# A change to a kernel

A Trainium2 kernel in raw Bass. Each change is traced through the code before it is run; then its result is given, and at the end why.

## The inputs

From the reference program:

~~~python
D_MODEL = 1024
BATCH = 1
SEQ = 512
DEPTH = 1
D_INNER = 2 * D_MODEL
D_ATTN = D_INNER // 2
D_SSM = D_INNER - D_ATTN
SB_HEAD_DIM = 64
SB_HEADS = D_ATTN // SB_HEAD_DIM
SSM_HEAD_DIM = 64
SSM_HEADS = D_SSM // SSM_HEAD_DIM
SSM_GROUPS = 2
SSM_STATE = 128
CONV_WIDTH = 4
SSD_CHUNK = 128
Q_BLOCK = 128
NORM_EPS = 1e-6
D_XBC = D_SSM + 2 * SSM_GROUPS * SSM_STATE
D_PROJ = 4 * D_ATTN + D_XBC + SSM_HEADS + D_SSM
DT_MIN = 1e-3
DT_MAX = 1e-1
DEPTH_2 = 2
ROPE_THETA = 500000.0
D_FF = 4 * D_MODEL
N_EVEN = (DEPTH_2 + 1) // 2
N_ODD = DEPTH_2 // 2
A_HEADS = 8
A_HEAD_DIM = 64
A_WIDTH = A_HEADS * A_HEAD_DIM
A_ROT_DIM = A_HEAD_DIM // 4
IDX_HEADS = 16
IDX_DIM = 64
TOPK_MAX = 256
B_GROUPS = 8
B_GROUP_DIM = 64
B_WIDTH = B_GROUPS * B_GROUP_DIM
CONV_WIDTH_2 = 3
EVEN_COLS = (A_WIDTH, A_WIDTH, A_WIDTH,
             IDX_HEADS * IDX_DIM, IDX_DIM, IDX_HEADS,
             B_WIDTH, B_WIDTH, B_WIDTH)
EVEN_IN_WIDTH = sum(EVEN_COLS)
EVEN_OUT_WIDTH = A_WIDTH + B_WIDTH
def setup_inputs(seed=0):
    out = dict(first_inputs(seed))
    for name, value in second_inputs(seed + 1).items():
        if name != "x":
            out[name + "_2"] = value
    return out
def setup_inputs(seed=0):
    import zlib
    import numpy as np
    out = dict(_drawn_inputs(seed))
    spreads = {}
    factors = {'conv_b': 4.149,
     'norm_mix_post_2': 3.173,
     'norm_ffn_pre_2': 3.345,
     'norm_ffn_post_2': 3.465,
     'odd_q_norm_2': 8.0,
     'odd_kv_norm_2': 4.819}
    for name, (base, spread) in spreads.items():
        noise = np.random.default_rng([zlib.crc32(name.encode()), seed]).standard_normal(out[name].shape)
        drawn = base * np.exp(spread * noise) if base else spread * noise
        out[name] = jnp.asarray(drawn.astype(out[name].dtype))
    for name, factor in factors.items():
        out[name] = (out[name] * factor).astype(out[name].dtype)
    return out
~~~

## The kernel

This version passes the check below. Parts that the changes do not touch are left out, as marked.

~~~python
import math
from contextlib import ExitStack
import concourse.bass as bass
from concourse import mybir
F32 = mybir.dt.float32
F32R = mybir.dt.float32r
I32 = mybir.dt.int32
ACT = mybir.ActivationFunctionType
ALU = mybir.AluOpType
AX = mybir.AxisListType.X
P = 128
SEQ = 512
DM = 1024
TT = SEQ // P
KT = DM // P
UNIT = 2048
# ... lines 17 to 23 left out
HD = 64
# ... lines 25 to 27 left out
A_H = 8
TOPK = 128
C_H = 16
C_QK = 96
C_NOPE = 64
# ... lines 33 to 39 stand in the diff
CLAMP = 20.0
IDX_AT = {1: 0, 2: 256, 3: 640}
def phase_table():
# ... lines 43 to 49 stand in the diff
        ("v2", 2, rounds(1)), ("gates", 6, rounds(3)), ("wo2", 4, rounds(2)), ("mlp0", 32, rounds(24)),
        ("dq", 2, rounds(1)), ("dkv", 2, rounds(1)), ("uq", 3, rounds(3)),
        ("ukv", 2, ([4] * 4, [4, 4, 4, 2])), ("wo3", 4, rounds(2)), ("mlp1", 32, rounds(24)),
    ]
    unit, free, full, table = 0, [0] * 4, [0] * 4, {}
    for name, units, (f, g) in rows:
        table[name] = (unit, list(free), list(full), units)
        unit += units
        free = [a + b for a, b in zip(free, f)]
        full = [a + b for a, b in zip(full, g)]
# ... lines 60 to 66 stand in the diff
    for name, groups, is_split in rows:
        table[name] = (n, split)
        n += groups
        split += groups * is_split
    return table
def build_program(nc, x, c, w_ada, b_ada, norm_in_gain, w_in, conv_w, conv_b, dt_bias, a_log, d_skip,
# ... lines 73 to 76 left out
    PH = phase_table()
# ... lines 78 to 80 left out
    def S(name):
        if name not in sems:
            sems[name] = ctx.enter_context(nc.semaphore(name))
        return sems[name]
    cursor = [(nc.sbuf_base + 63) // 64 * 64]
    place = {}
    def at(name, shape, dtype=F32, offset=None):
        size = 4
        for n in shape[1:]:
            size *= n
        if offset is None:
            offset = cursor[0]
            cursor[0] += (size + 31) // 32 * 32
        place[name] = offset
        return nc.alloc_sbuf_tensor_at(name, shape, dtype, offset=offset)
    wraw = [at(f"wraw{s}", [P, UNIT]) for s in range(2)]
    whi = [at(f"whi{s}", [P, UNIT], F32R) for s in range(2)]
    wlo = [at(f"wlo{s}", [P, UNIT], F32R) for s in range(2)]
    hhi = at("hhi", [P, KT, SEQ], F32R)
    hlo = at("hlo", [P, KT, SEQ], F32R)
    xres = at("xres", [P, TT, DM])
    ident = at("ident", [P, P])
    identr = at("identr", [P, P], F32R)
    ones = at("ones", [P, P])
# ... lines 105 to 119 left out
    rstd = at("rstd", [P, 16, TT])
# ... lines 121 to 125 left out
    cosm = at("cosm", [P, TT, 16])
    sinm = at("sinm", [P, TT, 16])
    row_a = at("row_a", [P, DM])
    row_b = at("row_b", [P, DM])
    A0 = cursor[0]
    KB = 1024
# ... lines 132 to 139 stand in the diff
    pos_f = arena("pos_f", [P, TT], 64.25)
    freq = arena("freq", [P, 24], 64.5)
# ... lines 142 to 148 stand in the diff
    kt = arena("kt", [P, KT, SEQ], 16)
    vo = arena("vo", [P, TT, DM], 32)
    sb_l = arena("sb_l", [P, 1280], 48)
    sb_hi = arena("sb_hi", [P, 1280], 53, F32R)
    sb_lo = arena("sb_lo", [P, 1280], 58, F32R)
# ... lines 154 to 205 left out
    mx3 = arena("mx3", [P, 4, TT], 14)
    den3 = arena("den3", [P, 4, TT], 14.5)
    mix3 = arena("mix3", [P, TT, DM], 27)
    assert A0 + 102 * KB <= nc.sbuf_usable_end, (A0, nc.sbuf_usable_end)
    PDT = ctx.enter_context(nc.psum_tensor("PDT", [P, 4, SEQ], F32))
# ... lines 211 to 224 stand in the diff
    SB_AT = {1: (0, 0), 3: (0, 384), 2: (1, 0), 0: (2, 0)}
    QB_AT = {3: (0, 0), 2: (1, 0), 0: (1, 384), 1: (2, 0)}
    QB_FIRST = {3: 0, 2: 512, 0: 896, 1: 1024}
    def kmajor(w):
        return w.rearrange("(k p) n -> p k n", p=P)
    w_ada_v, w_in_v, w_out_v = kmajor(w_ada[0]), kmajor(w_in[0]), kmajor(w_out[0])
# ... lines 231 to 235 left out
    def wview(t, kn, n):
        return t[:, 0:kn * n].rearrange("p (k n) -> p k n", k=kn)
    def fl(ap):
        return ap.bitcast(F32)
# ... lines 240 to 245 left out
    def dyn(t, i, b):
        return t[:, bass.ds(i * 4 + b, 1), :]
    def phase_done(eng, name):
        names = list(PH)
        after = PH[names[names.index(name) + 1]][1]
        for b in range(4):
            if after[b] > PH[name][1][b]:
                eng.wait_ge(S(f"bank_free{b}"), after[b])
    def full_wait(eng, name, b, r, unit):
        if b < 3:
            eng.wait_ge(S(f"bank_full{b}"), r + (PH[name][2][b] + 1))
        else:
            eng.wait_ge(S("w_used"), unit + 1)
# ... lines 259 to 284 left out
    def _(sp):
        def load(dst, src, sem="params"):
            sp.dma_start(dst, src).then_inc(S(sem), 16)
        def unit(u, par, kn, n, src):
            if not isinstance(u, int) or u >= 2:
                sp.wait_ge(S("w_split"), u - 1)
            sp.dma_start(wview(wraw[par], kn, n), src).then_inc(S(f"w_loaded{par}"), 16)
        def columns(name, w, n_chunks, c0, k0=0):
            u0 = PH[name][0]
            def body(i):
                cc = c0 + i * 512 if isinstance(i, int) else sp.snap(i * 512 + c0)
# ... lines 296 to 300 left out
        def mlp(name, j):
            u0 = PH[name][0]
            def up(i, d):
                cc = i * 1024 + 512 * d if isinstance(i, int) else sp.snap(i * 1024 + 512 * d)
# ... lines 305 to 312 left out
            with sp.Fori(0, 3) as i:
                four(i, 2, up(i, 1))
                four(i, 4, down(i, 0))
                four(i, 6, up(i, 2))
                four(i, 8, down(i, 1))
# ... lines 318 to 342 stand in the diff
        load(prm_a[C_SSG:C_SSG + 8, :], ssm_norm_gain[0].rearrange("(k p) -> k p", p=P))
        load(prm_b[C_QN:C_QN + 3, :], odd_q_norm_2[0].rearrange("(k p) -> k p", p=P))
        load(prm_b[C_KN:C_KN + 2, :], odd_kv_norm_2[0].rearrange("(k p) -> k p", p=P))
        load(prm_b[C_CW2:C_CW2 + 12, :], even_conv_w_2[0].rearrange("j (k p) -> (j k) p", p=P))
        load(small[:, 0:16], dt_bias[0].partition_broadcast(P))
        load(small[:, 16:32], a_log[0].partition_broadcast(P))
# ... lines 349 to 357 stand in the diff
        u0 = PH["dt"][0]
        unit(u0, u0 % 2, 8, 16, w_in_v[:, :, 4 * DM + 1536:4 * DM + 1552])
        columns("z_attn", w_in_v, 2, 3 * DM)
        columns("wout_a", w_out_v, 2, 0)
        columns("wout_s", w_out_v, 2, 0, k0=8)
        sp.wait_ge(S("y_gated"), TT)
        load(xres[:, :, :], x[0].rearrange("(t p) n -> p t n", p=P), "x_again")
        load(row_c[:, :], norm_mix_pre_2[0].partition_broadcast(P), "row_pre")
        columns("qi", w_even_v, 1, 1536)
# ... lines 367 to 373 stand in the diff
        u0 = PH["gates"][0]
        for i, cc in enumerate((2640 + 512, 2640 + 1024, 2640)):
            for h in range(2):
                unit(u0 + 2 * i + h, (u0 + h) % 2, 4, 512, w_even_v[:, 4 * h:4 * h + 4, cc:cc + 512])
        sp.wait_ge(S("first_out"), TT)
        load(row_a[:, :], norm_ffn_post_2[0].partition_broadcast(P), "row_ffn0")
# ... lines 380 to 384 left out
        sp.wait_ge(S("conv2_done"), 4)
        load(row_c[:, :], norm_ffn_pre_2[0].partition_broadcast(P), "row_pre")
        mlp("mlp0", 0)
        sp.wait_ge(S("post_mix0"), TT)
        load(row_b[:, :], norm_mix_post_2[1].partition_broadcast(P), "row_mix1")
        sp.wait_ge(S("ffn0_made"), TT)
# ... lines 391 to 404 left out
        sp.wait_ge(S("tr_read"), TR["lat"][0])
        load(row_c[:, :], norm_ffn_pre_2[1].partition_broadcast(P), "row_pre")
        mlp("mlp1", 1)
        sp.wait_ge(S("post_ffn0"), TT)
        load(row_a[:, :], norm_ffn_post_2[1].partition_broadcast(P), "row_ffn1")
        for t in range(TT):
            sp.wait_ge(S("post_ffn1"), t + 1)
            sp.dma_start(out[0, t * P:(t + 1) * P, :], xres[:, t, :]).then_inc(S("stored"), 16)
        sp.wait_ge(S("stored"), 16 * TT)
    @block.tensor
# ... lines 415 to 421 stand in the diff
            hi, lo = act
            wh, wl = wview(whi[ws], kn, nn), wview(wlo[ws], kn, nn)
            for k in range(kn):
                sth, stl = hi[:, k0 + k, t * P:t * P + P], lo[:, k0 + k, t * P:t * P + P]
                mm(bank, sth, wh[:, k, c0:c0 + n], start=start and k == 0, stop=False)
                mm(bank, sth, wl[:, k, c0:c0 + n], start=False, stop=False)
                last = mm(bank, stl, wh[:, k, c0:c0 + n], start=False, stop=stop and k == kn - 1)
            return last
        def fm(bank, act, k0, ws, f, start, stop):
            hi, lo = act
            wh, wl = wview(whi[ws], 4, 512), wview(wlo[ws], 4, 512)
            for k in range(4):
                sth, stl = wh[:, k, f * P:f * P + P], wl[:, k, f * P:f * P + P]
# ... lines 435 to 438 left out
        def full(last, b):
            last.then_inc(S("w_used" if b == 3 else f"bank_full{b}"), 1)
        def two_units(name, first, r, i, stride, feature_major, n=512):
            u0 = PH[name][0] + first
            for h in range(2):
                unit_wait(i * stride + (u0 + h))
                for b in range(4):
                    if h == 0:
                        bank_wait(name, b, r)
                    if feature_major:
                        last = fm(PD[b], (hhi, hlo), 4 * h, (u0 + h) % 2, b, h == 0, h == 1)
                    else:
                        last = tm(PD[b][:, 0:n], n, (hhi, hlo), k_tile(name, h), (u0 + h) % 2, 4, n, 0, h == 0,
                                  h == 1, b)
                    if h == 1:
                        full(last, b)
                if h == 0:
                    last.then_inc(S("w_used"), 1)
        def chunks(name, n, feature_major):
            loop(pe, n, lambda i: two_units(name, 0, i, i, 2, feature_major))
        def transposes(name, nk, src, first=0):
            for k in range(first, nk):
                n = TR[name][0] + k
                pe.wait_ge(S("tr_read"), max(TR[name][0], n - 3))
                for t in range(TT):
                    last = nc.tensor.transpose(PM[:, k % 4, t * P:t * P + P], src(t, k), ident[:, :])
                last.then_inc(S("tr_done"), 1)
        def tile_transposes(name, first=0, end=TT):
            for n in range(2 * first, 2 * end):
                t, q = n // 2, n % 2
                pe.wait_ge(S(f"{name}_made"), t + 1)
                pe.wait_ge(S("tr_read"), max(TR[name][0], TR[name][0] + n - 3))
# ... lines 471 to 473 left out
                last.then_inc(S("tr_done"), 1)
        def tiles_and_units(tiles, name, n):
            tile_transposes(tiles, 0, 2)
            u0 = PH[name][0]
            for h in range(2):
                for b in range(4):
                    if b == 0:
                        unit_wait(u0 + h)
                    if h == 0:
                        pe.wait_ge(S("tr_read"), TR[tiles][0] + 2 * (b + 1))
                        bank_wait(name, b, 0)
# ... lines 485 to 489 left out
                if h == 0:
                    last.then_inc(S("w_used"), 1)
        def transposed(name, nk):
            pe.wait_ge(S("tr_read"), TR[name][0] + nk)
        def mlp(name, layer):
# ... lines 495 to 497 left out
            def down(par, first, r, i, m):
                pe.wait_ge(S("hidden_ready"), m * 4 + (32 * layer + 4))
                for h in range(2):
                    unit_wait(i * 8 + (u0 + first + h))
                    for b in range(4):
                        bank_wait(name, b, r + h)
# ... lines 504 to 506 left out
            with pe.Fori(0, 3) as i:
                up(2, i * 6 + 1, i)
                down(0, 4, i * 6 + 2, i, i * 2)
                up(6, i * 6 + 4, i)
                down(1, 8, i * 6 + 5, i, i * 2 + 1)
            up(2, 19, 3)
# ... lines 513 to 539 stand in the diff
            for n, blocks in enumerate(SB_CHUNKS):
                if h:
                    pe.wait_ge(S("sb_weights"), 3 * (h - 1) + n + 1)
                for m, (s, c0) in enumerate(blocks):
                    w = SEQ - s * P
                    mm(PM[:, n, c0:c0 + w], kt[p0:p0 + HD, ft, s * P:s * P + P], qt[p0:p0 + HD, ft, s * P:SEQ],
                       start=m == 0, stop=False, skip_group_check=True)
            for n, blocks in enumerate(SB_CHUNKS):
                for s, c0 in blocks:
                    last = mm(PM[:, n, c0:c0 + P], identr[:, :], mask_t[:, :], start=False, stop=False,
                              skip_group_check=True)
                last.then_inc(S("sb_z"), 1)
        def sb_tails(h):
            for n, blocks in enumerate(SB_CHUNKS):
                pe.wait_ge(S("sb_split"), 3 * h + max(n + 1, 2))
                for m, (s, c0) in enumerate(blocks):
                    for j in range(s, TT):
                        cj, cc = SB_AT[j]
# ... lines 558 to 561 left out
                        for part in (sb_hi, sb_lo):
                            last = mm(o, st[:, :], part[:, a:a + w], start=False,
                                      stop=m == len(blocks) - 1 and j == TT - 1 and part is sb_lo,
                                      skip_group_check=True)
                last.then_inc(S("sb_tail"), 1)
        def sb_values(h):
# ... lines 568 to 570 left out
            for t in range(TT):
                for s in range(t + 1):
                    cj, cc = SB_AT[s]
                    a = SB_FIRST[cj] + cc + (t - s) * P
                    last = mm(PM[:, 3, (h % 2) * 256 + t * HD:(h % 2) * 256 + t * HD + HD], sb_w[:, a:a + P],
                              vo[:, s, h * HD:h * HD + HD], start=s == 0, stop=s == t)
# ... lines 577 to 582 stand in the diff
            bank_wait(name, 3, 0)
            wh, wl = wview(whi[u % 2], KT, n), wview(wlo[u % 2], KT, n)
            for k in range(KT):
                mm(PD[3][0:n, :], wh[:, k, :], hhi[:, k, :], start=k == 0, stop=False)
                mm(PD[3][0:n, :], wh[:, k, :], hlo[:, k, :], start=False, stop=False)
                last = mm(PD[3][0:n, :], wl[:, k, :], hhi[:, k, :], start=False, stop=k == KT - 1)
            last.then_inc(S("w_used"), 1)
        def turn_narrow(name, n, bank):
            pe.wait_ge(S("bank_free3"), PH[name][1][3] + 1)
# ... lines 592 to 594 left out
        def piece(name, r, h, b):
# ... lines 596 to 599 left out
            if b == 0:
                unit_wait(u)
            if h == 0:
                bank_wait(name, b, r)
# ... lines 604 to 609 left out
            elif b == 3:
                last.then_inc(S("w_used"), 1)
# ... lines 612 to 640 left out
        mm(PM[:, 3, 128:192], ones[:, :], dts[:, 1, :], start=True, stop=True).then_inc(S("scan_cum"), 1)
# ... lines 642 to 648 left out
        for half in range(2):
            pe.wait_ge(S("y_attn_made"), TT * (half + 1))
# ... lines 651 to 698 left out
        tiles_and_units("mix0", "qi", 512)
# ... lines 700 to 703 left out
        for half in range(2):
# ... lines 705 to 723 left out
        def logits(n, q, k):
            X = PX[n % 2]
            for t in (3, 2, 0, 1):
                b, c0 = QB_AT[t]
# ... lines 728 to 744 left out
        def values(n, pt, v):
            c0 = 256 * (n % 2)
# ... lines 747 to 838 left out
    def _(act):
        def hi(i, base, stride):
            if isinstance(i, int):
                i, base = 0, i * stride + base
                if base >= PH["end"][0]:
                    return
            act.wait_ge(S(f"w_loaded{base % 2}"), i * (8 * stride) + 16 * (base // 2 + 1))
            if base >= 2:
                act.wait_ge(S("w_used"), i * stride + (base - 1))
            nc.scalar.activation(whi[base % 2][:, :], wraw[base % 2][:, :], ACT.Copy).then_inc(S("w_hi"), 1)
        def rounds(name, n, dst=None, func=ACT.Copy, scale=1.0, unrolled=False):
            u0 = PH[name][0]
            def body(i):
                hi(i, u0 + 1, 2)
                hi(i, u0 + 2, 2)
                for b in range(4):
                    if dst is not None:
                        full_wait(act, name, b, i, i * 2 + (u0 + 1))
                        nc.scalar.activation(dst(i, b), PD[b], func, scale=scale).then_inc(S(f"bank_free{b}"), 1)
            if unrolled:
                for i in range(n):
                    body(i)
            else:
                loop(act, n, body)
        def split_tiles(name, nk, gain, k0, after):
            act.wait_ge(S("w_used"), PH[after][0])
            for k in range(nk):
                act.wait_ge(S("tr_done"), TR[name][0] + k + 1)
                nc.scalar.activation(hhi[:, k0 + k, :], PM[:, k % 4, :], ACT.Copy, scale=gain(k))\
                    .then_inc(S("tr_hi"), 1)
        def copy_tiles(name, nk, dst, scale=lambda k: 1.0, func=ACT.Copy, first=0):
# ... lines 870 to 882 left out
        def inverse_rms(s, t, src, d=DM, first_half=False):
            square(src, stat[:, s, t:t + 1])
            act.wait_ge(S("squares"), n_squares[0])
            nc.scalar.activation(stat[:, s, t:t + 1], stat[:, s, t:t + 1], ACT.Ln, scale=1.0 / d,
                                 bias=stat0[:, s, t:t + 1] if first_half else eps[:, :]).then_inc(S("logs"), 1)
# ... lines 888 to 891 left out
        def half_square(s, t, src):
            square(src, stat0[:, s, t:t + 1])
            act.wait_ge(S("squares"), n_squares[0])
            nc.scalar.activation(stat0[:, s, t:t + 1], stat0[:, s, t:t + 1], ACT.Identity, scale=1.0 / DM,
                                 bias=eps[:, :]).then_inc(S("logs"), 1)
            n_logs[0] += 1
        def norm_tiles(s, result, x_ready, name, after, early=None):
            for step, t in NORM_ORDER:
# ... lines 900 to 906 left out
                else:
                    if t == 0:
                        act.wait_ge(S("w_used"), PH[after][0])
                    for q in range(2):
                        n = 2 * t + q
                        act.wait_ge(S("tr_done"), TR[name][0] + n + 1)
# ... lines 913 to 915 left out
        def output_layer(name, s, m):
            u0 = PH[name][0]
            hi(0, u0 + 2, 0)
            for b in range(4):
                full_wait(act, name, b, 0, u0 + 1)
                half_square(s, b, PD[b])
                nc.scalar.activation(m[:, b, 0:512], PD[b], ACT.Copy).then_inc(S(f"bank_free{b}"), 1)
            hi(0, u0 + 3, 0)
            hi(0, u0 + 4, 0)
        def second_half(name):
            def result(t):
                full_wait(act, name, t, 1, PH[name][0] + 3)
                return PD[t]
            return result
        def mlp(name, layer):
            u0 = PH[name][0]
            def up(first, r, i, m):
# ... lines 933 to 935 left out
                def relu(b):
                    full_wait(act, name, b, r, i * 8 + (u0 + first + 1))
                    if b >= 2:
                        act.wait_ge(S("hidden_ready"), base + (b - 1))
                    nc.scalar.activation(mh_r[:, b % 2, :], PD[b], ACT.Relu).then_inc(S(f"bank_free{b}"), 1)
# ... lines 941 to 967 left out
        def mlp_sums(name, s):
            for h in range(2):
                def result(t):
                    act.wait_ge(S(f"bank_free{t}"), PH[name][1][t] + 23 + h)
                    return mixm[:, t, 512 * h:512 * h + 512]
                if h == 0:
                    for t in range(TT):
# ... lines 975 to 991 stand in the diff
            for n in range(3):
                a = slice(SB_FIRST[n], SB_FIRST[n] + SB_WIDE[n])
                act.wait_ge(S("sb_clamped"), 3 * h + n + 1)
                nc.scalar.activation(sb_l[:, a], sb_l[:, a], ACT.Exp).then_inc(S("sb_exp"), 1)
                act.wait_ge(S("sb_exp"), 3 * h + n + 1)
                nc.scalar.activation(sb_l[:, a], sb_l[:, a], ACT.Ln, bias=1.0).then_inc(S("sb_ln"), 1)
            if h:
                act.wait_ge(S("sb_tail"), 3 * h)
            for n in range(3):
                a = slice(SB_FIRST[n], SB_FIRST[n] + SB_WIDE[n])
                act.wait_ge(S("sb_softplus"), 3 * h + n + 1)
                nc.scalar.activation(sb_hi[:, a], sb_l[:, a], ACT.Copy).then_inc(S("sb_high"), 1)
# ... lines 1004 to 1012 left out
        def after_piece(name, r, h, b):
# ... lines 1014 to 1017 left out
            if h == 1 and name != "z_attn":
                full_wait(act, name, b, r, u)
# ... lines 1020 to 1025 left out
                nc.scalar.activation(dst, PD[b], ACT.Copy).then_inc(S(f"bank_free{b}"), 1)
        act.wait_ge(S("angles"), 1)
        nc.scalar.activation(sinall[:, :, :], ang[:, :, :], ACT.Sin).then_inc(S("sines"), 1)
        nc.scalar.activation(ang_s[:, :, :], ang[:, :, :], ACT.Sin, scale=0.5).then_inc(S("sines"), 1)
# ... lines 1030 to 1037 left out
        nc.scalar.activation(dts[:, 0, :], dts[:, 0, :], ACT.Ln, bias=1.0).then_inc(S("dt_ln"), 1)
# ... lines 1039 to 1043 left out
        for ct in range(8, XBC_T):
            if ct == 8:
                act.wait_ge(S("conv_sum"), XBC_T)
            nc.scalar.activation(xbc[:, ct, 0:SEQ], xbc[:, ct, 0:SEQ], ACT.Silu).then_inc(S("conv_done"), 1)
        def turned_scan(first, end):
            copy_tiles("scan", min(end, 8), lambda k: yt[:, :, k * P:k * P + P], func=ACT.Silu, first=first)
            copy_tiles("scan", end, lambda k: b_tm[:, :, (k - 8) * P:(k - 7) * P], first=max(first, 8))
        def scan_gate(t):
            nc.scalar.activation(zs[:, t, :], zs[:, t, :], ACT.Silu).then_inc(S("zs_silu"), 1)
        turned_scan(0, 5)
        for t in range(TT):
            act.wait_ge(S(f"bank_free{t}"), PH["z_attn"][1][t] + 1)
            nc.scalar.activation(za[:, t, 0:512], za[:, t, 0:512], ACT.Silu).then_inc(S("za_silu"), 1)
# ... lines 1057 to 1073 left out
        split_tiles("y_attn", 8, lambda k: col_a[:, C_SBG + k:C_SBG + k + 1], 0, "wout_a")
# ... lines 1075 to 1090 left out
        split_tiles("y_ssm", 8, lambda k: col_a[:, C_SSG + k:C_SSG + k + 1], 0, "wout_s")
# ... lines 1092 to 1130 left out
        def exps(n, p, m, d):
# ... lines 1132 to 1136 left out
            for q, t in enumerate((3, 2, 0, 1)):
                b, c0 = QB_AT[t]
                w = (t + 1) * P
                act.wait_ge(S("att_max"), 4 * n + (1, 3, 3, 4)[q])
                nc.scalar.activation(p[s][:, QB_FIRST[t]:QB_FIRST[t] + w], PX[s][:, b, c0:c0 + w], ACT.Exp, scale=-1.0,
                                     bias=m[:, n % 4, t:t + 1], accum_out=d[:, n % 4, t:t + 1]).then_inc(S("att_exps"), 1)
# ... lines 1143 to 1178 left out
        for n in range(3):
            hi(0, u0 + n + 1, 0)
            for t in range(TT):
                full_wait(act, "uq", t, n, u0 + n)
                nc.scalar.activation(q_tm[:, t, 512 * n:512 * n + 512], PD[t], ACT.Copy)\
                    .then_inc(S(f"bank_free{t}"), 1)
        u0 = PH["ukv"][0]
        for n in range(2):
            hi(0, u0 + n + 1, 0)
            for r in range(2):
                for t in range(TT):
                    if t == 3 and r == 0:
                        act.wait_ge(S("bank_full3"), PH["ukv"][2][3] + n + 1)
                    else:
                        full_wait(act, "ukv", t, 2 * n + r, u0 + n)
# ... lines 1194 to 1196 left out
                    nc.scalar.activation(v3[:, t, h0 * HD:(h0 + 4) * HD].rearrange("p (h d) -> p h d", d=HD),
                                         kv[:, :, 64:128], ACT.Copy).then_inc(S(f"bank_free{t}"), 1)
        def turned_q(h):
            act.wait_ge(S("tr_done"), TR["heads"][0] + 2 * h + 1)
            nc.scalar.activation(qth[h % 2][0:C_QK, :], PDT[0:C_QK, 3, :], ACT.Copy, scale=-C_QK ** -0.5)\
                .then_inc(S("tr_read"), 1)
# ... lines 1203 to 1220 left out
    def _(pool):
# ... lines 1222 to 1237 left out
        g.memset(ident[:, :], 0.0).then_inc(S("filled"), 1)
        g.memset(ones[:, :], 1.0).then_inc(S("filled"), 1)
# ... lines 1240 to 1252 left out
                        pattern=[[-1, P]], channel_multiplier=1)
        g.affine_select(out=mask_t[:, :], in_=scratch[:, :], compare_op=ALU.is_gt, fill=NEG, base=0,
                        pattern=[[1, P]], channel_multiplier=-1)
        g.tensor_copy(neg_one[:, :], scratch1[:, :]).then_inc(S("masks"), 1)
        for j in range(8):
# ... lines 1258 to 1268 stand in the diff
        lo(0, PH["dt"][0] + 1, 0)
        pairs("z_attn", 2)
        pairs("wout_a", 2)
        pairs("wout_s", 2)
        pairs("qi", 1)
# ... lines 1274 to 1305 left out
    def _(dve):
        v = nc.vector
        chained = [0]
        def link(ins):
            chained[0] += 1
            ins.then_inc(S("dve_chain"), 1)
            dve.wait_ge(S("dve_chain"), chained[0])
        def split_tiles(name, nk, gain, k0):
            for k in range(nk):
                dve.wait_ge(S("tr_hi"), TR[name][1] + k + 1)
                v.scalar_tensor_tensor(out=hlo[:, k0 + k, :], in0=PM[:, k % 4, :], scalar=gain(k),
                                       in1=fl(hhi[:, k0 + k, :]), op0=ALU.mult, op1=ALU.subtract)\
                    .then_inc(S("tr_read"), 1)
        def norm_tiles(s, order, first, onto_x, name, row_wait):
            dve.wait_ge(S("row_pre"), row_wait)
            for step, t in order:
# ... lines 1322 to 1331 left out
                else:
                    for q in range(2):
# ... lines 1334 to 1336 left out
                        v.tensor_tensor(hlo[tile_lo], PM[:, n % 4, :].rearrange("p (k c) -> p k c", k=4),
                                        fl(hhi[tile_lo]), ALU.subtract).then_inc(S("tr_read"), 1)
        def rope(view, heads, half, c, s, tmp, sem=None):
            for n, (out, a, b, op) in enumerate(rotation(view, heads, half, c, s, tmp)):
                ins = v.tensor_tensor(out, a, b, op)
                if n == 5 and sem is not None:
# ... lines 1343 to 1377 stand in the diff
                             freq[:, :].unsqueeze(1).to_broadcast([P, TT, 24]), ALU.mult))
        link(v.tensor_scalar(ang_n[:, :, :], ang[:, :, :], 1.0 / (2 * math.pi), ROUNDER, ALU.mult, ALU.add))
        link(v.tensor_scalar(ang_n[:, :, :], ang_n[:, :, :], -ROUNDER, None, ALU.add))
        for part in TWO_PI:
            link(v.scalar_tensor_tensor(out=ang[:, :, :], in0=ang_n[:, :, :], scalar=-part, in1=ang[:, :, :],
                                        op0=ALU.mult, op1=ALU.add))
# ... lines 1384 to 1396 left out
        def narrow_out(name, n):
            dve.wait_ge(S("w_used"), PH[name][0] + 1)
            v.tensor_copy(tall[0:n, :], PD[3][0:n, :]).then_inc(S("bank_free3"), 1)
        def dt_raw():
            dve.wait_ge(S("dt_turned"), 1)
            v.tensor_tensor(dts[:, 5, :].rearrange("p (t h) -> p t h", t=TT),
                            PD[3][:, 0:64].rearrange("p (t h) -> p t h", t=TT),
                            small[:, 0:16].unsqueeze(1).to_broadcast(rows4), ALU.add).then_inc(S("bank_free3"), 1)
            dve.wait_ge(S("bank_free3"), PH["z_attn"][1][3])
            v.tensor_scalar(dts[:, 0, :], dts[:, 5, :], CLAMP, None, ALU.min).then_inc(S("dt_clamped"), 1)
        def convolution(ct):
            acc = conv_acc[:, ct % 2, :]
            dve.wait_ge(S(f"bank_free{ct % 4}"), PH["xbc"][1][ct % 4] + ct // 4 + 1)
# ... lines 1410 to 1413 left out
            col = [col_a[:, C_CW + 12 * j + ct:C_CW + 12 * j + ct + 1] for j in range(4)]
# ... lines 1415 to 1418 left out
            v.scalar_tensor_tensor(out=xbc[:, ct, 0:SEQ], in0=xbc[:, ct, 3:3 + SEQ], scalar=col[3], in1=acc,
                                   op0=ALU.mult, op1=ALU.add).then_inc(S("conv_sum"), 1)
        for h in range(H1):
# ... lines 1422 to 1433 left out
            for n in range(3):
                a = slice(SB_FIRST[n], SB_FIRST[n] + SB_WIDE[n])
                dve.wait_ge(S("sb_high"), 3 * h + n + 1)
                v.tensor_tensor(sb_lo[:, a], sb_l[:, a], fl(sb_hi[:, a]), ALU.subtract).then_inc(S("sb_split"), 1)
# ... lines 1438 to 1444 left out
        for b in range(TT):
            full_wait(dve, "z_attn", b, 0, PH["z_attn"][0] + 1)
            v.tensor_copy(za[:, b, 0:512], PD[b]).then_inc(S(f"bank_free{b}"), 1)
# ... lines 1448 to 1454 left out
        def gated_attention(half):
            for t in range(TT):
# ... lines 1457 to 1460 left out
                cols = slice(512 * half, 512 * half + 512)
# ... lines 1462 to 1482 left out
        split_tiles("y_attn", 8, lambda k: col_a[:, C_SBG + k:C_SBG + k + 1], 0)
# ... lines 1484 to 1486 left out
        for t in range(TT):
# ... lines 1488 to 1496 left out
            for g in range(GROUPS):
                n = 2 * t + g
                cols = slice(g * 512, g * 512 + 512)
# ... lines 1500 to 1531 left out
        split_tiles("y_ssm", 8, lambda k: col_a[:, C_SSG + k:C_SSG + k + 1], 0)
        dve.wait_ge(S("x_again"), 16)
        def add_mix(b, i):
            full_wait(dve, "wout_s", b, i, PH["wout_s"][0] + 2 * i + 1)
            cols = slice(512 * i, 512 * i + 512)
# ... lines 1537 to 1547 left out
        norm_tiles(3, FIRST_ORDER, lambda t: add_mix(t, 1), last_norm, "mix0", 16)
# ... lines 1549 to 1608 left out
        for f in range(4):
            dve.wait_ge(S(f"bank_free{f}"), PH["gates"][1][f] + 2)
            link(v.tensor_tensor(gc[:, f, 2:SEQ + 2], gc[:, f, 2:SEQ + 2], xi[:, f, :], ALU.mult))
            col = [col_b[:, C_CW2 + 4 * j + f:C_CW2 + 4 * j + f + 1] for j in range(3)]
# ... lines 1613 to 1621 left out
        def row_least(n, m, far):
            for q, t in enumerate((3, 2, 0, 1)):
                b, c0 = QB_AT[t]
# ... lines 1625 to 1720 left out
            v.tensor_copy(kth[h % 2][0:C_QK, :], PDT[0:C_QK, 3, :]).then_inc(S("tr_read"), 1)
# ... lines 1722 to 1737 left out
        last = post_norm(13, mixm, row_a, "post_ffn1")
# ... lines 1739 to 1764 left out
~~~

## The check

Each version is built for the chip and then run in the instruction-level simulator with its race detector on. The run must end, and the outputs must be finite and agree with the reference within bounds. A version can fail by a data race, a semaphore race, a deadlock, NaN or inf, wrong values, a read of memory that it has not written, or a refusal by the build. The simulator fills memory that was never written with NaN and refuses most reads of bytes that still belong to an earlier tile. The race detector takes semaphore waits and drains, with what follows from them, as order. Queue order serves between TensorE's matmuls and transposes, except in the row-tile case below; on another engine it does not order a compute instruction's write after an earlier compute instruction's read, whatever the distance. It also counts as data races, when nothing orders them, two engines on one PSUM bank and 32-partition quadrant, reads included; two matmuls from different row tiles of one tiling mode into one bank and quadrant; and two Pool instructions in which different Q7 cores both read or both write the same 16 partitions, the cores being counted from each operand's start partition. A wait on an engine's compute instruction covers its earlier compute instructions. Most reads of SBUF or PSUM bytes last written under another tensor's name are refused, padding included.

## Change 1, to the kernel above

~~~diff
--- before.py
+++ after.py
@@ -33,7 +33,7 @@
 Q_RANK = 384
 KV_RANK = 256
 THETA = 500000.0
-N_PARAMS = 12
+N_PARAMS = 11
 ROUNDER = 1.5 * 2.0 ** 23
 TWO_PI = [6.28125, 1014 / 2.0 ** 19, 2 * math.pi - 6.28125 - 1014 / 2.0 ** 19]
 PI_BELOW = 3.1415925
@@ -43,7 +43,7 @@
     def rounds(n):
         return [n] * 4, [n, n, n, 0]
     rows = [
-        ("ada_ss", 0, ([1] * 4, [0] * 4)), ("ada_g", 0, ([1, 1, 0, 0], [0] * 4)), ("q", 4, rounds(2)), ("k", 4, rounds(2)), ("v", 4, rounds(2)),
+        ("q", 4, rounds(2)), ("k", 4, rounds(2)), ("v", 4, rounds(2)),
         ("xbc", 6, rounds(3)), ("z_ssm", 4, rounds(2)), ("dt", 1, ([0, 0, 0, 2], [0] * 4)),
         ("z_attn", 4, rounds(2)), ("wout_a", 4, rounds(2)),
         ("wout_s", 4, rounds(2)), ("qi", 2, rounds(1)), ("kiw", 1, ([0, 0, 0, 1], [0] * 4)), ("qi2", 2, rounds(1)), ("qk2", 4, rounds(2)),
@@ -60,7 +60,7 @@
     table["end"] = (unit, list(free), list(full), 0)
     return table
 def transpose_table():
-    rows = [("params", 2, 0), ("h", 8, 1), ("scan", 10, 0), ("y_attn", 8, 1), ("y_ssm", 8, 1), ("mix0", 8, 1),
+    rows = [("params", 2, 0), ("scan", 10, 0), ("y_attn", 8, 1), ("y_ssm", 8, 1), ("mix0", 8, 1),
             ("qi", 8, 0), ("ki", 1, 0), ("qk", 8, 0), ("attn", 4, 1), ("ffn0", 8, 1), ("mix1", 8, 1),
             ("cq", 3, 1), ("ckv", 2, 1), ("heads", 2 * C_H, 0), ("lat", 8, 1), ("ffn1", 8, 1)]
     n, split, table = 0, 0, {}
@@ -132,8 +132,10 @@
     def arena(name, shape, kb, dtype=F32):
         return at(name, shape, dtype, offset=A0 + int(kb * KB))
     xn = arena("xn", [P, TT, DM], 0)
-    b_row = arena("b_row", [P, 2 * DM], 40)
-    mod = arena("mod", [P, 2 * DM], 48)
+    xt = arena("xt", [P, KT, SEQ], 32)
+    hf = arena("hf", [P, KT, SEQ], 0)
+    acc = [arena(f"acc{n}", [P, 512], kb) for n, kb in enumerate((16, 18, 20, 22, 56, 58))]
+    prm_c = arena("prm_c", [64, P], 61)
     prm_a = arena("prm_a", [P, P], 60)
     prm_b = arena("prm_b", [32, P], 60.5)
     pos_i = arena("pos_i", [P, TT], 64, I32)
@@ -142,7 +144,9 @@
     ang = arena("ang", [P, TT, 24], 65)
     ang_n = arena("ang_n", [P, TT, 24], 66)
     ang_s = arena("ang_s", [P, TT, 24], 67)
-    silu_c = arena("silu_c", [P, KT, P], 70)
+    silu_c = arena("silu_c", [P, KT], 66.5)
+    colc = arena("colc", [P, 32], 66.625)
+    modc = arena("modc", [P, 2, KT], 66.75)
     gate = arena("gate", [P, DM], 98)
     row_c = arena("row_c", [P, DM], 52)
     qt = arena("qt", [P, KT, SEQ], 0)
@@ -211,14 +215,14 @@
     PM = ctx.enter_context(nc.psum_tensor("PM", [P, 4, SEQ], F32))
     PD = [PDT[:, b, :] for b in range(4)]
     PX = [PM, PDT]
-    ada_places = [place[w] for w in ("whi0", "whi1", "wlo0", "wlo1")]
-    ada_places += [place[w] + half * 8 * KB for w in ("hhi", "hlo") for half in range(2)]
-    ada_places += [A0 + kb * KB for kb in (16, 24, 32, 78)]
-    ADA_SLOTS = [at(f"w_ada{n}", [P, UNIT], offset=o) for n, o in enumerate(ada_places)]
-    ADA_COLUMNS = [DM, DM + 512, 0, 512, 2 * DM, 2 * DM + 512]
-    C_C, C_CW, C_CB, C_SBG, C_SSG = 0, 8, 56, 68, 76
+    ADA_SLOTS = [place["hhi"], place["hhi"] + 8 * KB, place["hlo"], place["hlo"] + 8 * KB]
+    ADA_SLOTS += [A0 + kb * KB for kb in (48, 68, 76, 84)]
+    ADA_SLOTS = [at(f"w_ada{n}", [P, UNIT], offset=o) for n, o in enumerate(ADA_SLOTS)]
+    ADA_COLUMNS = [DM, 0, DM + 512, 512, 2 * DM, 2 * DM + 512]
+    B_SHIFT, B_SCALE, B_GAIN = 0, 8, 24
+    C_CW, C_CB, C_SBG, C_SSG = 0, 48, 60, 68
     C_QN, C_KN, C_CW2 = 0, 3, 5
-    ROWS_A, ROWS_B = 84, 17
+    ROWS_A, ROWS_B = 76, 17
     SB_CHUNKS = [[(1, 0), (3, 384)], [(2, 0)], [(0, 0)]]
     SB_FIRST = [0, 512, 768]
     SB_WIDE = [512, 256, 512]
@@ -318,25 +322,26 @@
             four(3, 2, up(3, 1))
             four(3, 4, down(3, 0))
             four(3, 6, down(3, 1))
-        load(prm_a[C_C:C_C + 8, :], c.rearrange("a (k p) -> (a k) p", p=P), "params_c")
-        def ada(first, end):
-            for n in range(first, end):
-                cc = ADA_COLUMNS[n // 2]
-                load(wview(ADA_SLOTS[n], 4, 512), w_ada_v[:, 4 * (n % 2):4 * (n % 2) + 4, cc:cc + 512],
-                     f"ada_loaded{n}")
-        ada(0, 4)
-        load(b_row[:, :], b_ada[0][0:2 * DM].partition_broadcast(P), "rows_mod")
-        load(row_a[:, :], norm_in_gain[0].partition_broadcast(P), "rows_mod")
-        ada(4, 6)
-        load(xres[:, :, :], x[0].rearrange("(t p) n -> p t n", p=P), "x_loaded")
-        ada(6, 8)
+        load(prm_c[0:8, :], c.rearrange("a (k p) -> (a k) p", p=P), "params_c")
+        load(prm_c[8:32, :], b_ada[0].rearrange("(k p) -> k p", p=P), "params_c")
+        load(prm_c[32:40, :], norm_in_gain[0].rearrange("(k p) -> k p", p=P), "params_c")
+        def ada(n):
+            cc = ADA_COLUMNS[n // 2]
+            load(wview(ADA_SLOTS[n if n < 8 else n - 4], 4, 512), w_ada_v[:, 4 * (n % 2):4 * (n % 2) + 4, cc:cc + 512],
+                 f"ada_loaded{n if n < 8 else n - 4}")
+        def first_unit(h):
+            unit(h, h, 4, 512, w_in_v[:, 4 * h:4 * h + 4, 0:512])
+        for t in range(TT):
+            load(xres[:, t, :], x[0, t * P:(t + 1) * P, :], f"x_loaded{t}")
+        for n in range(3):
+            ada(n)
+        first_unit(0)
+        for n in range(3, 7):
+            ada(n)
+        first_unit(1)
+        ada(7)
         with nc.allow_non_contiguous_dma(reason="512 positions"):
             load(pos_i[:, :], positions_2[0].rearrange("(t p) -> p t", p=P))
-        ada(8, 10)
-        load(row_b[:, :], b_ada[0][2 * DM:3 * DM].partition_broadcast(P))
-        ada(10, 12)
-        for h in range(2):
-            unit(h, h, 4, 512, w_in_v[:, 4 * h:4 * h + 4, 0:512])
         load(prm_a[C_CW:C_CW + 48, :], conv_w[0].rearrange("j (k p) -> (j k) p", p=P))
         load(prm_a[C_CB:C_CB + 12, :], conv_b[0].rearrange("(k p) -> k p", p=P))
         load(prm_a[C_SBG:C_SBG + 8, :], sb_norm_gain[0].rearrange("(k p) -> k p", p=P))
@@ -349,9 +354,14 @@
         load(small[:, 32:48], d_skip[0].partition_broadcast(P))
         for h in range(2):
             unit(2 + h, h, 4, 512, w_in_v[:, 4 * h:4 * h + 4, 512:1024])
+        sp.wait_ge(S("pe_pieces"), 3)
+        ada(8)
+        for n in range(9, 12):
+            sp.wait_ge(S("dve_pieces"), n - 6)
+            ada(n)
+        load(row_b[:, :], b_ada[0][2 * DM:3 * DM].partition_broadcast(P), "row_gate")
         columns("k", w_in_v, 2, DM)
         columns("v", w_in_v, 2, 2 * DM)
-        sp.wait_ge(S("h_made"), TT)
         load(row_a[:, :], norm_f_gain.partition_broadcast(P), "row_f")
         columns("xbc", w_in_v, 3, 4 * DM)
         columns("z_ssm", w_in_v, 2, 4 * DM + 1552)
@@ -367,7 +377,7 @@
         u0 = PH["kiw"][0]
         unit(u0, u0 % 2, 8, 80, w_even_v[:, :, 2560:2640])
         columns("qi2", w_even_v, 1, 2048)
-        phase_done(sp, "ada_g")
+        sp.wait_ge(S("gate_made"), 2)
         load(row_b[:, :], norm_mix_post_2[0].partition_broadcast(P), "row_mix0")
         columns("qk2", w_even_v, 2, 0)
         columns("v2", w_even_v, 1, DM)
@@ -415,7 +425,8 @@
     def _(pe):
         mm = nc.tensor.matmul
         def bank_wait(name, b, r):
-            pe.wait_ge(S(f"bank_free{b}"), r + PH[name][1][b])
+            if name != "q" or r:
+                pe.wait_ge(S(f"bank_free{b}"), r + PH[name][1][b])
         def unit_wait(u):
             pe.wait_ge(S("w_split"), u + 1)
         def tm(bank, n, act, k0, ws, kn, nn, c0, start, stop, t):
@@ -513,27 +524,72 @@
             down(0, 4, 20, 3, 6)
             down(1, 6, 22, 3, 7)
         pe.wait_ge(S("masks"), 1)
-        pe.wait_ge(S("params_c"), 16)
-        nc.tensor.transpose(PM[:, 3, 0:8], prm_a[0:8, :], ident[0:8, 0:8]).then_inc(S("tr_done"), 1)
+        pe.wait_ge(S("params_c"), 48)
+        nc.tensor.transpose(PM[:, 3, 0:40], prm_c[0:40, :], ident[0:40, 0:40]).then_inc(S("tr_done"), 1)
+        def turn_x(t):
+            pe.wait_ge(S("xn_made"), t + 1)
+            for q in range(2):
+                if t >= 2:
+                    pe.wait_ge(S(f"xt_read{q}"), t - 1)
+                bank = PD[2 * (t % 2) + q]
+                for k in range(4):
+                    last = nc.tensor.transpose(bank[:, k * P:k * P + P], xn[:, t, (4 * q + k) * P:(4 * q + k + 1) * P],
+                                               ident[:, :])
+                last.then_inc(S("xt_turned"), 1)
+        def weigh(n, bank, col, fresh):
+            pe.wait_ge(S(f"ada_loaded{n}"), 16)
+            w = wview(ADA_SLOTS[n], 4, 512)
+            for j in range(4):
+                for k in range(4):
+                    last = mm(PM[:, bank, col + j:col + j + 1], w[:, k, j * P:j * P + P], silu_c[:, k:k + 1],
+                              start=fresh and j == 0 and k == 0, stop=False, skip_group_check=True)
+            last.then_inc(S("pe_pieces"), 1)
+        def total(chunk, bank, col, fresh, made):
+            pe.wait_ge(S("dve_pieces"), made)
+            for j in range(4):
+                last = mm(PM[:, bank, col + j:col + j + 1], acc[chunk][:, j * P:j * P + P], ones[:, 0:1],
+                          start=fresh and j == 0, stop=True, skip_group_check=True)
+            return last
+        turn_x(0)
         pe.wait_ge(S("c_ready"), 1)
-        for n in range(12):
-            j = n // 2
-            pe.wait_ge(S(f"ada_loaded{n}"), 16)
-            if n in (8, 10):
-                bank_wait("ada_g", j - 4, 0)
-            w = wview(ADA_SLOTS[n], 4, 512)
-            for k in range(4):
-                last = mm(PD[j % 4], silu_c[:, 4 * (n % 2) + k, :], w[:, k, :], start=n % 2 == 0 and k == 0,
-                          stop=n % 2 == 1 and k == 3)
-            last.then_inc(S("ada_used"), 1)
+        weigh(0, 0, 0, True)
+        turn_x(1)
+        turn_x(2)
+        turn_x(3)
+        weigh(2, 0, 4, False)
+        total(0, 0, 0, False, 1)
+        total(1, 0, 4, False, 2).then_inc(S("mod_sum"), 1)
+        weigh(4, 1, 0, True)
+        def first_half(h):
+            unit_wait(h)
+            if h == 0:
+                pe.wait_ge(S("xt_read0"), TT)
+                pe.wait_ge(S("xt_read1"), TT)
+            for f in range(4):
+                wh, wl = wview(whi[h], 4, 512), wview(wlo[h], 4, 512)
+                for k in range(4):
+                    if f == 0:
+                        pe.wait_ge(S("h_made"), 4 * h + k + 1)
+                    sth, stl = wh[:, k, f * P:f * P + P], wl[:, k, f * P:f * P + P]
+                    mm(PD[f], sth, hhi[:, 4 * h + k, :], start=h == 0 and k == 0, stop=False)
+                    mm(PD[f], sth, hlo[:, 4 * h + k, :], start=False, stop=False)
+                    last = mm(PD[f], stl, hhi[:, 4 * h + k, :], start=False, stop=h == 1 and k == 3)
+                if h == 1:
+                    full(last, f)
+            if h == 0:
+                last.then_inc(S("w_used"), 1)
+        first_half(0)
+        total(2, 1, 0, False, 3)
+        total(3, 1, 4, False, 5).then_inc(S("mod_sum"), 1)
+        first_half(1)
+        two_units("q", 2, 1, 0, 2, True)
         pe.wait_ge(S("params"), 16 * N_PARAMS)
         nc.tensor.transpose(PM[:, 2, 0:ROWS_A], prm_a[0:ROWS_A, :], ident[0:ROWS_A, 0:ROWS_A])
         nc.tensor.transpose(PM[:, 2, P:P + ROWS_B], prm_b[0:ROWS_B, :], ident[0:ROWS_B, 0:ROWS_B]).then_inc(S("tr_done"), 1)
-        pe.wait_ge(S("h_made"), TT)
-        transposes("h", 8, lambda t, k: xn[:, t, k * P:k * P + P])
-        transposed("h", 8)
-        chunks("q", 2, True)
         chunks("k", 2, True)
+        for i in range(2):
+            pe.wait_ge(S("dve_pieces"), 7 + 2 * i)
+            mm(PM[:, i, :], ones[:, :], acc[4 + i][:, :], start=True, stop=True).then_inc(S("gate_sum"), 1)
         chunks("v", 2, False)
         def sb_scores(h):
             p0, ft = HD * (h % 2), h // 2
@@ -577,6 +633,8 @@
             last.then_inc(S("sb_pv"), 1)
         for name in ("q", "k", "v"):
             phase_done(pe, name)
+        pe.wait_ge(S("tr_read"), 2)
+        pe.wait_ge(S("gate_made"), 2)
         def narrow(name, n):
             u = PH[name][0]
             unit_wait(u)
@@ -975,17 +1033,36 @@
                         half_square(s, t, result(t))
             return result
         act.wait_ge(S("tr_done"), 1)
-        nc.scalar.activation(silu_c[:, :, :], PM[:, 3, 0:8].unsqueeze(2).to_broadcast([P, KT, P]), ACT.Silu)\
-            .then_inc(S("c_ready"), 1)
+        nc.scalar.activation(silu_c[:, :], PM[:, 3, 0:8], ACT.Silu).then_inc(S("c_ready"), 1)
         nc.scalar.preload_act_table_set("natural_log_exp_and_others")
-        act.wait_ge(S("x_loaded"), 16)
         act.wait_ge(S("filled"), 5)
+        def turned_x(t):
+            act.wait_ge(S("xt_turned"), 2 * t + 1)
+            nc.scalar.activation(xt[:, 0:4, t * P:t * P + P], PD[2 * (t % 2)].rearrange("p (k c) -> p k c", k=4),
+                                 ACT.Copy).then_inc(S("xt_read0"), 1)
         for t in range(TT):
+            act.wait_ge(S(f"x_loaded{t}"), 16)
             inverse_rms(0, t, xres[:, t, :])
-        act.wait_ge(S("ada_used"), 2)
+            if t:
+                turned_x(t - 1)
+        turned_x(TT - 1)
+        def modulated(half):
+            act.wait_ge(S("mod_made"), half + 1)
+            act.wait_ge(S(f"xt_read{half}"), TT)
+            for k in range(4 * half, 4 * half + 4):
+                nc.scalar.activation(hhi[:, k, :], xt[:, k, :], ACT.Identity, scale=modc[:, 0, k:k + 1],
+                                     bias=modc[:, 1, k:k + 1]).then_inc(S("h_hi"), 1)
         hi(0, 0, 0)
-        split_tiles("h", 8, lambda k: 1.0, 0, "ada_ss")
-        rounds("q", 2, lambda i, b: dyn(qt, i, b), scale=HD ** -0.5, unrolled=True)
+        modulated(0)
+        hi(0, 1, 0)
+        modulated(1)
+        for r in range(2):
+            for u in ((2,), (3, 4))[r]:
+                hi(0, u, 0)
+            for b in range(4):
+                full_wait(act, "q", b, r, 2 * r + 1)
+                nc.scalar.activation(qt[:, 4 * r + b, :], PD[b], ACT.Copy, scale=HD ** -0.5)\
+                    .then_inc(S(f"bank_free{b}"), 1)
         rounds("k", 2, lambda i, b: dyn(kt, i, b))
         rounds("v", 2, lambda i, b: vo[:, b, bass.ds(i * 512, 512)])
         def sb_head(h):
@@ -1258,11 +1335,11 @@
             g.memset(freq[:, j:j + 1], THETA ** (-2.0 * j / 16))
         for j in range(16):
             g.memset(freq[:, 8 + j:9 + j], THETA ** (-2.0 * j / 32)).then_inc(S("freqs"), 1)
-        pool.wait_ge(S("ada_used"), 4)
         lo(0, 0, 0)
         pairs("q", 2)
         pairs("k", 2)
         pairs("v", 2)
+        pool.wait_ge(S("gate_made"), 2)
         g.memset(xbc[:, :, 0:3], 0.0).then_inc(S("pads"), 1)
         pairs("xbc", 3)
         pairs("z_ssm", 2)
@@ -1343,35 +1420,68 @@
                     ins.then_inc(sem, 1)
                 elif n in (3, 5):
                     link(ins)
-        for j, c0 in enumerate((DM, DM + 512, 0, 512)):
-            dve.wait_ge(S("ada_used"), 2 * j + 2)
-            if j == 0:
-                dve.wait_ge(S("rows_mod"), 32)
-            v.tensor_tensor(mod[:, c0:c0 + 512], PD[j], b_row[:, c0:c0 + 512], ALU.add).then_inc(S(f"bank_free{j}"), 1)
-            if j == 3:
-                dve.wait_ge(S("bank_free3"), 1)
-            if j < 2:
-                dve.wait_ge(S(f"bank_free{j}"), 1)
-                link(v.scalar_tensor_tensor(out=mod[:, c0:c0 + 512], in0=mod[:, c0:c0 + 512], scalar=1.0,
-                                            in1=row_a[:, c0 - DM:c0 - DM + 512], op0=ALU.add, op1=ALU.mult))
-            if j == 1:
-                for t in range(TT):
-                    dve.wait_ge(S("rms0"), t + 1)
-                    v.scalar_tensor_tensor(out=xn[:, t, :], in0=xres[:, t, :], scalar=rstd[:, 0, t:t + 1],
-                                           in1=mod[:, DM:2 * DM], op0=ALU.mult, op1=ALU.mult)\
-                        .then_inc(S("h_scaled"), 1)
+        dve.wait_ge(S("c_ready"), 1)
+        link(v.tensor_copy(colc[:, :], PM[:, 3, 8:40]))
+        def turned_x(t):
+            dve.wait_ge(S("xt_turned"), 2 * t + 2)
+            v.tensor_copy(xt[:, 4:8, t * P:t * P + P], PD[2 * (t % 2) + 1].rearrange("p (k c) -> p k c", k=4))\
+                .then_inc(S("xt_read1"), 1)
+        def weigh(n, fresh):
+            dve.wait_ge(S(f"ada_loaded{n if n < 8 else n - 4}"), 16 if n < 8 else 32)
+            w, a = wview(ADA_SLOTS[n if n < 8 else n - 4], 4, 512), acc[n // 2][:, :]
+            for k in range(4):
+                col = silu_c[:, 4 * (n % 2) + k:4 * (n % 2) + k + 1]
+                if fresh and k == 0:
+                    op = v.tensor_scalar(a, w[:, k, :], col, None, ALU.mult)
+                else:
+                    op = v.scalar_tensor_tensor(out=a, in0=w[:, k, :], scalar=col, in1=a, op0=ALU.mult, op1=ALU.add)
+                if k < 3:
+                    link(op)
+            op.then_inc(S("dve_pieces"), 1)
+        def modulation(half):
+            cols = slice(4 * half, 4 * half + 4)
+            dve.wait_ge(S("mod_sum"), half + 1)
+            v.tensor_tensor(modc[:, 1, cols], PM[:, half, 4:8], colc[:, B_SHIFT + 4 * half:B_SHIFT + 4 * half + 4], ALU.add)
+            link(v.tensor_tensor(modc[:, 0, cols], PM[:, half, 0:4], colc[:, B_SCALE + 4 * half:B_SCALE + 4 * half + 4],
+                                 ALU.add))
+            v.scalar_tensor_tensor(out=modc[:, 0, cols], in0=modc[:, 0, cols], scalar=1.0,
+                                   in1=colc[:, B_GAIN + 4 * half:B_GAIN + 4 * half + 4], op0=ALU.add, op1=ALU.mult)\
+                .then_inc(S("mod_made"), 1)
+            dve.wait_ge(S("mod_made"), half + 1)
+            dve.wait_ge(S(f"xt_read{half}"), TT)
+            for k in range(4 * half, 4 * half + 4):
+                link(v.tensor_scalar(hf[:, k, :], xt[:, k, :], modc[:, 0, k:k + 1], modc[:, 1, k:k + 1], ALU.mult,
+                                     ALU.add))
+                dve.wait_ge(S("h_hi"), k + 1)
+                v.tensor_tensor(hlo[:, k, :], hf[:, k, :], fl(hhi[:, k, :]), ALU.subtract).then_inc(S("h_made"), 1)
         for t in range(TT):
-            dve.wait_ge(S("h_scaled"), t + 1)
-            v.tensor_tensor(xn[:, t, :], xn[:, t, :], mod[:, 0:DM], ALU.add).then_inc(S("h_made"), 1)
-        dve.wait_ge(S("params"), 16 * N_PARAMS)
-        for j in range(2):
-            dve.wait_ge(S("ada_used"), 8 + 2 * j + 2)
-            v.tensor_tensor(gate[:, 512 * j:512 * j + 512], PD[j], row_b[:, 512 * j:512 * j + 512], ALU.add)\
-                .then_inc(S(f"bank_free{j}"), 1)
+            dve.wait_ge(S("rms0"), t + 1)
+            v.tensor_scalar(xn[:, t, :], xres[:, t, :], rstd[:, 0, t:t + 1], None, ALU.mult).then_inc(S("xn_made"), 1)
+            if t:
+                turned_x(t - 1)
+        turned_x(TT - 1)
+        dve.wait_ge(S("c_ready"), 1)
+        weigh(1, True)
+        weigh(3, True)
+        modulation(0)
+        weigh(5, True)
+        weigh(6, True)
+        dve.wait_ge(S("dve_pieces"), 4)
+        weigh(7, False)
+        modulation(1)
+        for n in range(8, 12):
+            if n % 2:
+                dve.wait_ge(S("dve_pieces"), n - 3)
+            weigh(n, n % 2 == 0)
         dve.wait_ge(S("tr_done"), 2)
         v.tensor_copy(col_a[:, 0:ROWS_A], PM[:, 2, 0:ROWS_A]).then_inc(S("tr_read"), 1)
         v.tensor_copy(col_b[:, 0:ROWS_B], PM[:, 2, P:P + ROWS_B]).then_inc(S("tr_read"), 1)
-        split_tiles("h", 8, lambda k: 1.0, 0)
+        dve.wait_ge(S("row_gate"), 16)
+        dve.wait_ge(S("params"), 16 * N_PARAMS)
+        for i in range(2):
+            dve.wait_ge(S("gate_sum"), i + 1)
+            v.tensor_tensor(gate[:, 512 * i:512 * i + 512], PM[:, i, :], row_b[:, 512 * i:512 * i + 512], ALU.add)\
+                .then_inc(S("gate_made"), 1)
         dve.wait_ge(S("freqs"), 16)
         link(v.tensor_copy(pos_f[:, :], pos_i[:, :]))
         link(v.tensor_tensor(ang[:, :, :], pos_f[:, :].unsqueeze(2).to_broadcast([P, TT, 24]),
~~~

### Trace

1. Hunks in order.
 - `N_PARAMS` becomes 11. The rows `ada_ss`, `ada_g` and `h` leave the phase and transpose tables.
 - Arena: `xt` at 32, `hf` at 0, six `acc` tiles (16, 18, 20, 22, 56, 58), `prm_c` at 61, small `silu_c`, `colc`, `modc`.
 - Eight ADA slots: halves of `hhi` and `hlo`, then 48, 68, 76, 84 KB. `C_*` offsets drop by 8.
 - SP: `prm_c` rows, `x_loaded{t}`, reordered `ada`, slots 4 to 7 reloaded, `row_b` on `row_gate`.
 - PE: `turn_x`, `weigh`, `total`, `first_half`, gate sums, two waits after `v`.
 - ACT: `turned_x`, `modulated`, unrolled `q`. Pool: `ada_used` wait replaced by a `gate_made` wait. DVE: new prologue.

2. Counts. `params` loads are now `pos_i`, four rows into `prm_a`, three into `prm_b`, three into `small`: 11. `params_c` has three loads, 48. `ROWS_A`: 48+12+8+8 = 76, matching offsets 0, 48, 60, 68.

3. Space.
 - `acc0` to `acc3` fill 16–24 and `xt` 32–48. Slot 4 is 48–56, `acc4`/`acc5` 56–60, `prm_a` 60–60.5, `prm_b` 60.5–61, `prm_c` 61–61.5.
 - `ang_n` ends at 66.375; `silu_c` takes 32 B at 66.5, `colc` 128 B at 66.625, `modc` 64 B at 66.75, `ang_s` starts at 67.
 - Slots 5 to 7 are 68–92 and `gate` starts at 98. The places of `scratch` and other early tiles are left out.

4. Does `hf` overwrite `xn` too early? `hf[:, 0:4]` covers 0–8 KB, which is `xn` tiles 0 and 1. `xt_read0` at 4 follows PE's q=0 transposes of t=3, so tiles 0 and 1 are finished. Half 1 covers tiles 2 and 3 and waits `xt_read1` at 4, after the last transpose.

5. PD banks in `turn_x`. t=0 uses banks 0, 1; t=1 uses 2, 3; t=2 reuses 0, 1 after `xt_read{q}` ≥ 1; t=3 waits 2. ACT reads the even bank at `xt_turned` 2t+1 and DVE the odd one at 2t+2. `first_half(0)` waits both counts at 4, which replaces the skipped `bank_wait` of `q`.

6. PM bank 0. `weigh(0,0,0,True)` starts once and clears the bank's bits; columns 1 to 3, and 4 to 7 in `weigh(2)`, find clear bits and overwrite, then accumulate. The Trainium skill's PSUM page gives exactly that for one `first_mm` per bank with disjoint columns. `total` adds `acc` against `ones[:, 0:1]`. Bank 1 repeats this; shift columns 4 to 7 are written first by `total(3)` with clear bits, correct because DVE weighs both 6 and 7 into `acc[3]`.

7. Could DVE read bank 0 while PE writes it? `modulation(0)` waits `mod_sum` 1, after which PE moves to bank 1. Bank 0 is next written by the gate sum, behind `dve_pieces` 7, after both modulations. Bank 3 is read by ACT, then by DVE after `c_ready`. The two readers are ordered.

8. `dve_pieces`: pieces 1, 3, 5, 6, 7, 8, 9, 10, 11 yield values 1 to 9. Totals wait 1, 2, 3, 5; gate sums 7 and 9. DVE waits 4 before `weigh(7)`, 6 before 9, 8 before 11, each being the producing half. Links order the in-place k steps.

9. Slot reuse. `ada(8)` into slot 4 waits `pe_pieces` 3, the end of `weigh(4)`. `ada(9..11)` wait `dve_pieces` 3, 4, 5, the readers of slots 5, 6, 7. The second load of each slot semaphore follows the consumer's wait at 16, so 16 and 32 do not blur.

10. Slots under `hhi`/`hlo`. ACT's `hhi[0:4]` covers slot 0, read by `weigh(0)`, ordered by `mod_sum` then `mod_made`. `hlo[0:4]` covers slot 2, read before the same `mod_sum`. Halves 4 to 7 cover slots 1 and 3, read by DVE pieces 1 and 2, which PE awaited before `mod_sum`. DVE's own write after read is therefore ordered by waits, not only by its queue.

11. Modulation values. Transposed rows: c 0–7, b_ada 8–31, gain 32–39, so `colc` holds shift at 0, scale at 8, gain at 24. `ADA_COLUMNS` gives chunks 0, 2 as scale and 1, 3 as shift. `modc[:, 0]` is (1+scale)·gain and `modc[:, 1]` is shift. Per-partition columns fit `xt`, whose partitions are features. The one unlinked write of `modc[:, 1]` is covered by the later link and `mod_made`.

12. `q` bookkeeping. `first_half` increments `w_used` at h=0 and through bank 3 at h=1, giving 2, and `bank_full0..2` to 1. `two_units("q", 2, 1, 0, 2, True)` uses units 2, 3 and waits `bank_free` 1. ACT does splits 0, 1, then 2, banks, 3, 4, banks: the old order of units. Round 1 waits `w_used` 4 for bank 3, matching.

13. Is there a cycle? SP's unit 2 needs `w_split` 1, unit 3 needs 2. ACT's `hi(0,0,0)` needs the x path, and `hi(0,1,0)` needs `modulated(0)`, whose inputs are loaded earlier. `ada(8)` follows, needing only early pieces. PE reaches the gate sums after `k`, whose units SP issues after those loads. DVE waits `gate_sum` while ACT, Pool and SP carry `k` without any DVE work visible. No loop appears.

14. Removed waits.
 - Pool's `ada_used` protected `wlo` as a slot, no longer one.
 - SP's `h_made` protected `row_a`'s old content, now absent.
 - `row_b` is refilled after `gate_made` 2. `xbc` pads wait `gate_made` 2, past every slot read.
 - Later PM use waits `tr_read` 2 and `gate_made` 2, which replaces `transposed("h", 8)`.
 - `tr_hi` starts at zero for `y_attn`, in step with the dropped split row.

15. Overwrites: `qt` over `hf` follows `bank_full`, after all eight `h_made`. `kt` over `acc0..3` follows `total(3)` in PE order. `vo` over `xt` follows all eight `h_made` too.

16. Operands: DVE takes at most one PSUM input, scalars are [P, 1] fp32, and all start at partition 0. `convolution` rebinds `acc` only locally. Whether an unseen DVE line rebinds it is left out.

17. No failure follows from the printed lines. The riskiest access is reuse of `hhi`/`hlo` as weight slots, closed by `dve.wait_ge(S("mod_sum"), half + 1)` and ACT's `mod_made` wait. What remains is unseen early tiles under 68–92 KB. The forecast is a pass.

Verdict before the run: it passes the check (chance of passing: 77 in 100).

### Result

The version passed the check. It also gave the right result on a Trainium2 chip.

## Why change 1 passed

A near version failed with a data race:

~~~text
RaceCondition: Single-core race (core 0)
WRITE(kt_105) without proper synchronization with prior op WRITE(acc_89) which is DVE instruction #59, but this WRITE is only synchronized with DVE instructions through #51.
[cut]
~~~

From that version to this one:

~~~diff
--- before.py
+++ after.py
@@ -135,5 +135,5 @@
     xt = arena("xt", [P, KT, SEQ], 32)
     hf = arena("hf", [P, KT, SEQ], 0)
-    acc = arena("acc", [P, 6, 512], 16)
+    acc = [arena(f"acc{n}", [P, 512], kb) for n, kb in enumerate((16, 18, 20, 22, 56, 58))]
     prm_c = arena("prm_c", [64, P], 61)
     prm_a = arena("prm_a", [P, P], 60)
@@ -548,5 +548,5 @@
             pe.wait_ge(S("dve_pieces"), made)
             for j in range(4):
-                last = mm(PM[:, bank, col + j:col + j + 1], acc[:, chunk, j * P:j * P + P], ones[:, 0:1],
+                last = mm(PM[:, bank, col + j:col + j + 1], acc[chunk][:, j * P:j * P + P], ones[:, 0:1],
                           start=fresh and j == 0, stop=True, skip_group_check=True)
             return last
@@ -590,5 +590,5 @@
         for i in range(2):
             pe.wait_ge(S("dve_pieces"), 7 + 2 * i)
-            mm(PM[:, i, :], ones[:, :], acc[:, 4 + i, :], start=True, stop=True).then_inc(S("gate_sum"), 1)
+            mm(PM[:, i, :], ones[:, :], acc[4 + i][:, :], start=True, stop=True).then_inc(S("gate_sum"), 1)
         chunks("v", 2, False)
         def sb_scores(h):
@@ -1429,5 +1429,5 @@
         def weigh(n, fresh):
             dve.wait_ge(S(f"ada_loaded{n if n < 8 else n - 4}"), 16 if n < 8 else 32)
-            w, a = wview(ADA_SLOTS[n if n < 8 else n - 4], 4, 512), acc[:, n // 2, :]
+            w, a = wview(ADA_SLOTS[n if n < 8 else n - 4], 4, 512), acc[n // 2][:, :]
             for k in range(4):
                 col = silu_c[:, 4 * (n % 2) + k:4 * (n % 2) + k + 1]
~~~

The easiest place to break was memory reuse under `kt`, which covers 16 to 32 KB of the arena. ACT writes it in `rounds("k", 2, lambda i, b: dyn(kt, i, b))`, ordered behind DVE by ACT's own `mod_made` waits and, furthest, through the PE's `k` matmuls, which follow the last `h_made` wait in `first_half(1)`. The PE's last earlier wait on DVE weighing is `total(3, 1, 4, False, 5)`, five pieces, which ends with `weigh(7, False)`. The waits for 7 and 9 pieces stand after `chunks("k", 2, True)`.

In the near version `acc = arena("acc", [P, 6, 512], 16)` filled 16 to 28 KB, so chunks 4 and 5 lay at 24 to 28 KB, under `kt` tiles 4 and 5. `weigh` 8 to 11 write those chunks, and nothing orders them before ACT's second round. The message says it: a `kt` write synchronised with DVE through #51 only, against an `acc` write in #59. It names no slice; counted from one over the printed DVE calls, #51 is the last of `modulation(1)`, whose `h_made` the PE awaits, and #59 is the last of `weigh(9, False)`, which writes chunk 4.

Here `enumerate((16, 18, 20, 22, 56, 58))` leaves only chunks 0 to 3 under `kt`, all finished by piece 5, and puts the late two at 56 to 60 KB. The deciding rule, that semaphore waits and what follows from them make the order, comes from the check's statement and the message.

The trace in hindsight. The forecast was right. Step 15 decided it: "`kt` over `acc0..3` follows `total(3)` in PE order", with step 3 placing `acc4`/`acc5` at 56–60 and step 8 giving the wait of 5. Step 17 named the `hhi`/`hlo` reuse as riskiest, not this one.

Step 1 is false in "`C_*` offsets drop by 8": `C_QN, C_KN, C_CW2` stay 0, 3, 5, and only `C_CW, C_CB, C_SBG, C_SSG` drop.

Steps 3 and 16 left unseen tenants and a possible rebinding of `acc` open, and step 13 found no cycle without seeing every line; the pass settles these for the simulator, and the correct chip run agrees.

To carry over. When scratch shares bytes with a later tensor, find for each slice its last writer and last reader and the last wait the new owner inherits; for a slice finished after that wait, put it elsewhere or give the new owner a later wait (or, for its own engine's work, an explicit drain).
